# A change to a kernel

A Trainium2 kernel in raw Bass. Each change is traced through the code before it is run; then its result is given, and at the end why.

## The inputs

From the reference program:

~~~python
D_MODEL = 1024
BATCH = 1
SEQ = 512
DEPTH = 2
N_MIXERS = 4
F32 = jnp.float32
ROPE_THETA = 10000.0
DEEPNORM_ALPHA = (2.0 * DEPTH) ** 0.25
DEEPNORM_BETA = (8.0 * DEPTH) ** -0.25
LN_EPS = 1e-5
NEG_INF = -1e30
D_FF = ((8 * D_MODEL + 3 * 256 - 1) // (3 * 256)) * 256
RWKV_HEAD_DIM = 64
RWKV_HEADS = D_MODEL // RWKV_HEAD_DIM
RWKV_LORA_DECAY = 64
RWKV_LORA_ICLR = 64
RWKV_LORA_GATE = 128
RWKV_GN_EPS = 64e-5
GDN_HEAD_DIM = 128
GDN_HEADS = D_MODEL // GDN_HEAD_DIM
GDN_CONV = 4
GDN_CHUNK = 64
GDN_QKV = 3 * GDN_HEADS * GDN_HEAD_DIM
GDN_PROJ = 4 * GDN_HEADS * GDN_HEAD_DIM + 2 * GDN_HEADS
DIFF_HEADS = 8
DIFF_HEAD_DIM = D_MODEL // (2 * DIFF_HEADS)
ATTN_Q_BLOCK = 128
SWA_HEAD_DIM = 64
SWA_Q_HEADS = D_MODEL // SWA_HEAD_DIM
SWA_KV_HEADS = SWA_Q_HEADS // 8
SWA_WINDOW = 128
SWA_QKV = (SWA_Q_HEADS + 2 * SWA_KV_HEADS) * SWA_HEAD_DIM
N_MIXERS_2 = 2
SSD_D_INNER = 2 * D_MODEL
SSD_HEAD_DIM = 64
SSD_N_HEADS = SSD_D_INNER // SSD_HEAD_DIM
SSD_N_GROUPS = 4
def setup_inputs(seed=0):
    out = dict(first_inputs(seed))
    for name, value in second_inputs(seed + 1).items():
        if name != "x":
            out[name + "_2"] = value
    return out
def setup_inputs(seed=0):
    import zlib
    import numpy as np
    out = dict(_drawn_inputs(seed))
    spreads = {}
    factors = {'rwkv_w1': 5.496,
     'rwkv_w2': 5.271,
     'rwkv_a0': 3.896,
     'rwkv_gn_g': 6.497,
     'rwkv_gn_b': 7.539,
     'gdn_norm_g': 6.526,
     'ssd_conv_b_2': 3.652,
     'ssd_d_2': 8.0,
     'ssd_norm_w_2': 4.989,
     'moe_b_router_group_2': 8.0,
     'moe_b_router_expert_2': 8.0}
    for name, (base, spread) in spreads.items():
        noise = np.random.default_rng([zlib.crc32(name.encode()), seed]).standard_normal(out[name].shape)
        drawn = base * np.exp(spread * noise) if base else spread * noise
        out[name] = jnp.asarray(drawn.astype(out[name].dtype))
    for name, factor in factors.items():
        out[name] = (out[name] * factor).astype(out[name].dtype)
    return out
~~~

## The kernel

This version passes the check below. Parts that the changes do not touch are left out, as marked.

~~~python
import concourse.bass as bass
import numpy as np
from concourse import mybir
from concourse.alu_op_type import AluOpType as ALU
from contextlib import ExitStack
F32 = mybir.dt.float32
I32 = mybir.dt.int32
U32 = mybir.dt.uint32
ACT = mybir.ActivationFunctionType
AX = mybir.AxisListType
P = 128
T = 512
D = 1024
TT = T // P
DK = D // P
BANK = 512
LAYERS = 2
ALPHA = (2.0 * LAYERS) ** 0.25
LN_EPS = 1e-5
D_FF = ((8 * D + 3 * 256 - 1) // (3 * 256)) * 256
FK = D_FF // P
CH = 128
NC = T // CH
A_MU, A_W0, A_A0, A_KK, A_KA, A_RK, A_C = 0, 48, 56, 64, 72, 80, 88
# ... lines 25 to 29 left out
class Stage:
    def __init__(self, nc, name):
        self.nc, self.name, self.stack, self.sems = nc, name, ExitStack(), []
    def sb(self, name, shape, dt=F32):
        return self.stack.enter_context(self.nc.sbuf_tensor(f"{self.name}_{name}", shape, dt))
    def ps(self, name, shape, dt=F32):
        return self.stack.enter_context(self.nc.psum_tensor(f"{self.name}_{name}", shape, dt))
    def sem(self, name):
        s = self.stack.enter_context(self.nc.semaphore(f"{self.name}_{name}"))
        self.sems.append(s)
        return s
    def __enter__(self):
        return self
    def __exit__(self, kind, value, trace):
        if kind is None:
            ids = sorted(s.num for s in self.sems)
            at = 0
            while at < len(ids):
# ... lines 48 to 50 left out
                self.nc.gpsimd.sem_clear(range(ids[at], ids[to] + 1))
                at = to + 1
# ... lines 53 to 55 left out
class Chain:
    def __init__(self, eng, sem, start=0):
        self.eng, self.sem, self.n = eng, sem, start
    def __call__(self, ins):
        self.n = self.n + 1
        ins.then_inc(self.sem, 1)
        self.eng.wait_ge(self.sem, self.n)
def accumulate(nc, out, pairs):
    for i, (lhsT, rhs) in enumerate(pairs):
        last = nc.tensor.matmul(out, lhsT, rhs, start=(i == 0), stop=(i == len(pairs) - 1))
# ... lines 66 to 98 stand in the diff
                step(nc.gpsimd.memset(k.ident[:, :], 0.0))
                step(nc.gpsimd.affine_select(out=k.ident[:, :], in_=k.ident[:, :], compare_op=ALU.not_equal,
                                             fill=1.0, base=0, pattern=[[-1, P]], channel_multiplier=1))
                step(nc.gpsimd.memset(k.causal[:, :, :], 1.0))
                for i, base in enumerate((-1, 0)):
# ... lines 104 to 109 left out
                for lv in range(7):
# ... lines 111 to 113 left out
                    for base, pattern, cm in ((0, [[-2 * b, g], [0, 2 * b]], 1),
                                              (b - 1, [[2 * b, g], [0, 2 * b]], -1),
                                              (-b, [[0, g], [1, 2 * b]], 0)):
                        step(nc.gpsimd.affine_select(out=m, in_=m, compare_op=ALU.is_ge, fill=0.0, base=base,
# ... lines 118 to 220 stand in the diff
        turned, taken_a, taken_d = st.sem("turned"), st.sem("taken_by_act"), st.sem("taken_by_dve")
        with nc.Block() as block:
# ... lines 223 to 233 left out
            def take(eng, half, taken):
                for g in range(half, TT * 2, 2):
                    tt = g // 2
                    eng.wait_ge(turned, g + 1)
                    if scale is None:
                        dst = k.ut[:, half * 4:half * 4 + 4, 1 + tt * P:1 + (tt + 1) * P]
                        src = ps[:, g % 4, :].rearrange("p (m t) -> p m t", m=4)
# ... lines 241 to 254 left out
            def _(act):
                take(act, 0, taken_a)
            @block.vector
            def _(dve):
                take(dve, 1, taken_d)
class Norm:
    def __init__(self, nc, k, st, ga, g, b, turn, out):
        self.nc, self.k, self.ga, self.g, self.b, self.turn, self.out = nc, k, ga, g, b, turn, out
# ... lines 263 to 266 left out
        self.first_done, self.second_done, self.turned, self.taken = (st.sem("first_half_done"), st.sem("second_half_done"),
                                                                      st.sem("turned"), st.sem("taken"))
        self.stored, self.pool_step = st.sem("stored"), st.sem("pool_step")
# ... lines 270 to 303 left out
        step = Chain(pool, self.pool_step)
# ... lines 305 to 336 left out
def project_norm_stage(nc, k, name, h, n_k, w, ga_row, ln_g, ln_b, turn, out):
    RING, PER = 4, 2
    loads = n_k // PER
    HEAD = max(0, loads - RING)
    with Stage(nc, name) as st:
        ring = st.sb("ring", [P, RING, PER, D])
# ... lines 343 to 346 left out
        loaded = [st.sem(f"loaded{i}") for i in range(RING)]
        rows_in, used, made, dstep = st.sem("rows_in"), st.sem("used"), st.sem("made"), st.sem("dve_step")
        wv = w.rearrange("(k p) n -> p k n", p=P)
        with nc.Block() as block:
            @block.sync
            def _(sp):
                for n in range(loads):
                    if n >= RING:
                        sp.wait_ge(used, n - RING + 1)
                    sp.dma_start(ring[:, n % RING, :, :], wv[:, n * PER:(n + 1) * PER, :]).then_inc(loaded[n % RING], 16)
                norm.store(sp)
# ... lines 358 to 382 left out
            def _(act):
                act.dma_start(g[:, :], row_broadcast(ln_g)).then_inc(rows_in, 16)
                act.dma_start(b[:, :], row_broadcast(ln_b)).then_inc(rows_in, 16)
                if ga is not None:
                    act.dma_start(ga[:, :], row_broadcast(ga_row)).then_inc(rows_in, 16)
# ... lines 388 to 393 left out
            def _(dve):
                step = Chain(dve, dstep)
                dve.wait_ge(rows_in, 48 if ga is not None else 32)
                for tt in range(TT):
                    dve.wait_ge(made, tt + 1)
                    norm.vector_tile(step, tt, [y[:, tt, half, :] for half in range(2)])
            @block.gpsimd
# ... lines 401 to 407 stand in the diff
        h = outer.sb("h", [P, FK, T])
        with Stage(nc, f"ffn_in{l}") as st:
# ... lines 410 to 474 stand in the diff
RWKV_DECAY = -float(np.exp(-0.5))
def inverse_stage(nc, k, name, lt, n_items):
    LEVELS = 7
    W = 4 * P
    with Stage(nc, name) as st:
        ltm = st.sb("ltm", [P, 2, 2, W])
        src = st.sb("src", [P, 2, W])
# ... lines 482 to 489 left out
        with nc.Block() as block:
# ... lines 491 to 530 left out
            def _(act):
                with act.Fori(0, N) as i:
# ... lines 533 to 535 left out
                    for lv in range(1, LEVELS):
                        for s in range(2):
                            n = i * (2 * LEVELS) + (2 * lv + s)
                            act.wait_ge(x_made, n + 1)
                            act.activation(lx[:, s, :], px[:, s, :], ACT.Copy).then_inc(x_taken, 1)
            @block.vector
            def _(dve):
                identity = k.ident[:, :].rearrange("p (a t) -> p a t", a=1).to_broadcast([P, 4, P])
                with dve.Fori(0, N) as i:
# ... lines 545 to 558 left out
                    for s in range(2):
                        dve.wait_ge(zt_made, i * (2 * LEVELS - 2) + (2 * (LEVELS - 2) + s + 1))
# ... lines 561 to 567 stand in the diff
        kh = outer.sb("kh", [P, DK, T])
        v = outer.sb("v", [P, TT, D])
        carry = outer.sb("carry", [P, DK, NC])
        bonus = outer.sb("bonus", [P, TT, RWKV_HEADS])
        with Stage(nc, "rwkv_proj") as st:
            CW, RING = 256, 2
            ring = st.sb("ring", [P, RING, DK, CW])
# ... lines 575 to 579 left out
            ps = st.ps("ps", [P, 8, BANK])
            loaded = [st.sem(f"loaded{i}") for i in range(RING)]
            lora_in, mixed, made, taken, dstep = (st.sem("lora_in"), st.sem("mixed"), st.sem("made"), st.sem("taken"),
                                                  st.sem("dve_step"))
            with nc.Block() as block:
                @block.sync
                def _(sp):
                    n = 0
                    for i in range(3):
                        wv = p["w_rkv"][i].rearrange("(k p) n -> p k n", p=P)
# ... lines 590 to 673 left out
                st.sem("dve_step"), st.sem("sq_done"), st.sem("norm_done"), st.sem("cum_done"), st.sem("exp_done"),
# ... lines 675 to 760 left out
        with Stage(nc, "rwkv_rec") as rec:
            ITEMS, GR = NC * 4, 4
# ... lines 763 to 766 left out
            with Stage(nc, "rwkv_low") as st:
                ps = st.ps("ps", [P, 2, 2, BANK])
                zeroed, made, taken = st.sem("zeroed"), st.sem("made"), st.sem("taken")
                with nc.Block() as block:
                    @block.gpsimd
                    def _(pool):
                        nc.gpsimd.memset(lt[:, :, :], 0.0).then_inc(zeroed, 1)
                    @block.tensor
                    def _(pe):
                        for n in range(ITEMS):
# ... lines 777 to 784 left out
                            last.then_inc(made, 1)
                    @block.vector
                    def _(dve):
                        dve.wait_ge(zeroed, 1)
                        for n in range(ITEMS):
                            dve.wait_ge(made, n + 1)
# ... lines 791 to 794 left out
                            last.then_inc(taken, 1)
            inverse_stage(nc, k, "rwkv_inv", lt, ITEMS)
            with Stage(nc, "rwkv_scan") as st:
# ... lines 798 to 802 left out
                ps = st.ps("ps", [P, 8, BANK])
                names = ("zeroed", "ka_made", "ka_taken", "rb_made", "rb_taken", "tok_made", "tok_taken", "rhs_made", "rhs_taken",
# ... lines 805 to 811 stand in the diff
                        nc.gpsimd.memset(ka[:, :, :, :, :, :], 0.0).then_inc(s["zeroed"], 1)
                        nc.gpsimd.memset(state[:, :, :], 0.0).then_inc(s["zeroed"], 1)
                    @block.tensor
                    def _(pe):
                        pe.wait_ge(s["zeroed"], 3)
                        def parts(n):
# ... lines 818 to 826 left out
                        def b_by_queries_and_turned(n):
                            if n >= 1:
                                pe.wait_ge(s["rhs_taken"], n)
                            for side, pair, j, f in parts(n):
                                last = nc.tensor.matmul(ps[:, 2 + side, pair * P:(pair + 1) * P], bh[f, j, chunk(n // GR)],
                                                        ar[f, j, 1, chunk(n // GR)], start=True, stop=True)
# ... lines 833 to 838 stand in the diff
                                                               src[:, 2 * (n % GR) + pair, chunk(n // GR)], k.ident[:, :])
# ... lines 840 to 842 left out
                        for n in range(ITEMS):
# ... lines 844 to 870 left out
                            for side, pair, j, f in hs:
# ... lines 872 to 874 left out
                                nc.tensor.matmul(out, rb[:, b, q * P:(q + 1) * P], u[:, b, q, :], start=False, stop=False)
# ... lines 876 to 881 stand in the diff
                                nc.tensor.matmul(out, tok[:, b, pair, f], u[:, b, q, :], start=True, stop=False)
                                last = nc.tensor.matmul(out, tok[:, b, 2 + pair, f], v[:, c, h * HD:(h + 1) * HD], start=False, stop=True)
                            last.then_inc(s["s_made"], 1)
                    @block.scalar
                    def _(act):
                        def take_turned(n):
                            act.wait_ge(s["tok_made"], n + 1)
                            act.activation(tok[:, n % 2, :, :], ps[:, 7, :].rearrange("p (a t) -> p a t", a=4), ACT.Copy).then_inc(s["tok_taken"], 1)
                        take_turned(0)
                        for n in range(ITEMS):
                            c, g, b = n // GR, n % GR, n % 2
                            act.wait_ge(s["u_made"], n + 1)
                            act.activation(u[:, b, :, :], ps[:, 6, 0:256].rearrange("p (a t) -> p a t", a=4), ACT.Copy).then_inc(s["u_taken"], 1)
# ... lines 895 to 897 left out
                            for side in range(2):
# ... lines 899 to 904 stand in the diff
                        dve.wait_ge(s["zeroed"], 3)
# ... lines 906 to 912 left out
                        def take_b(n):
                            dve.wait_ge(s["rb_made"], n + 1)
                            for side in range(2):
# ... lines 916 to 921 stand in the diff
                            c, g, b = n // GR, n % GR, n % 2
# ... lines 923 to 933 left out
                            if scale is not None:
# ... lines 935 to 940 stand in the diff
                diff, mix = st.sb("diff", [P, 2, T]), ar[:, :, 0, :]
                sg = st.sb("sg", [P, T])
                gng, gnb = st.sb("gng", [P, D]), st.sb("gnb", [P, D])
# ... lines 944 to 946 left out
                gate = st.ps("gate", [P, 2, BANK])
# ... lines 948 to 955 left out
                rows = lambda ap: ap.rearrange("p (a n) -> p a n", a=1).to_broadcast([P, TT, D])
# ... lines 957 to 1032 left out
def conv_projection_stage(nc, k, name, w_in, col0, n_tiles, dst, taps, tok_w, tok_dst, small_w, small_dst, bias=None):
    CW, RING = 256, 3
    chunks = [w_in[:, col0 + c * CW:col0 + (c + 1) * CW] for c in range(n_tiles * P // CW)]
# ... lines 1036 to 1041 left out
        ring = st.sb("ring", [P, RING, DK, CW])
# ... lines 1043 to 1045 left out
        ps = st.ps("ps", [P, 7, BANK])
        pss = st.ps("pss", [P, TT, NS])
        loaded = [st.sem(f"loaded{i}") for i in range(RING)]
        small_in, made, raw_done, conv_done, silu_done, tok_taken, zeroed, dstep, small_made, small_taken = (
            st.sem(n) for n in ("small_in", "made", "raw_done", "conv_done", "silu_done", "tok_taken", "zeroed", "dve_step",
                                "small_made", "small_taken"))
# ... lines 1052 to 1126 left out
    def __init__(self, st, name, shape):
        self.e = st.sb(f"{name}_e", shape)
        self.abs_done, self.ln_done, self.mid = st.sem("abs_done"), st.sem("ln_done"), st.sem("exp_mid")
    def vector(self, nc, dve, step, x):
        nc.vector.scalar_tensor_tensor(self.e[:, :, :], x, -1.0, x, ALU.mult, ALU.max).then_inc(self.abs_done, 1)
        dve.wait_ge(self.ln_done, 1)
        step(nc.vector.tensor_scalar(x, x, 0.0, None, ALU.max))
        step(nc.vector.tensor_tensor(x, x, self.e[:, :, :], ALU.add))
    def scalar(self, act):
        act.wait_ge(self.abs_done, 1)
        act.activation(self.e[:, :, :], self.e[:, :, :], ACT.Exp, scale=-1.0).then_inc(self.mid, 1)
        act.wait_ge(self.mid, 1)
        act.activation(self.e[:, :, :], self.e[:, :, :], ACT.Ln, bias=1.0).then_inc(self.ln_done, 1)
def transpose_stage(nc, k, name, jobs):
    with Stage(nc, name) as st:
        ps = st.ps("ps", [P, 4, BANK])
        made, taken_a, taken_d = st.sem("made"), st.sem("taken_by_act"), st.sem("taken_by_dve")
# ... lines 1144 to 1153 left out
            def _(act):
                for n in range(0, len(jobs), 2):
                    act.wait_ge(made, n + 1)
                    act.activation(jobs[n][1], ps[:, n % 4, :].rearrange("p (a t) -> p a t", a=4), ACT.Copy).then_inc(taken_a, 1)
            @block.vector
            def _(dve):
                for n in range(1, len(jobs), 2):
                    dve.wait_ge(made, n + 1)
                    nc.vector.tensor_copy(jobs[n][1], ps[:, n % 4, :].rearrange("p (a t) -> p a t", a=4)).then_inc(taken_d, 1)
def gdn_stages(nc, k, a, ga_row, ln_g, ln_b, turn, out):
    H, HW = GDN_HEADS, P
    w_in = a["gdn_w_in"][0]
    with Stage(nc, "gdn") as outer:
# ... lines 1167 to 1189 left out
                    def _(sp):
                        sp.dma_start(dt_row[:, :], row_broadcast(a["gdn_dt_bias"][0])).then_inc(s["rows_in"], 16)
                        sp.dma_start(alog_row[:, :], row_broadcast(a["gdn_a_log"][0])).then_inc(s["rows_in"], 16)
                        sp.wait_ge(s["rows_in"], 32)
# ... lines 1194 to 1247 left out
        with Stage(nc, "gdn_rec") as rec:
            ITEMS = NC * 2
# ... lines 1250 to 1254 left out
                ps = st.ps("ps", [P, 2, 4, BANK])
# ... lines 1256 to 1272 left out
                    def _(act):
                        for n in range(ITEMS):
                            act.wait_ge(s["arg_done"], n + 1)
                            act.activation(dec[:, n % 2, :, :], dec[:, n % 2, :, :], ACT.Exp).then_inc(s["exp_done"], 1)
# ... lines 1277 to 1305 left out
                            nc.vector.tensor_tensor(lt[:, n, :], lt[:, n, :], ps[:, b, 3, :], ALU.mult).then_inc(s["taken"], 1)
# ... lines 1307 to 1311 left out
                ps = st.ps("ps", [P, 6, 4, P])
# ... lines 1313 to 1317 left out
                    def _(pool):
                        nc.gpsimd.memset(state[:, :, :], 0.0).then_inc(s["zeroed"], 1)
# ... lines 1320 to 1404 left out
        rows_in, var_done, root_done, dstep = st.sem("rows_in"), st.sem("var_done"), st.sem("root_done"), st.sem("dve_step")
# ... lines 1406 to 1411 left out
            def _(sp):
                sp.dma_start(gr[:, :], row_broadcast(g_row)).then_inc(rows_in, 16)
                sp.wait_ge(rows_in, 16)
            @block.scalar
            def _(act):
                act.wait_ge(var_done, 1)
                act.activation(ss[:, :], ss[:, :], ACT.Sqrt).then_inc(root_done, 1)
# ... lines 1419 to 1437 left out
    w_in = a["ssd_w_in_2"][0]
# ... lines 1439 to 1457 left out
                sums = st.ps("sums", [P, 2, TT, H])
# ... lines 1459 to 1462 left out
                    def _(sp):
                        sp.dma_start(dt_row[:, :], row_broadcast(a["ssd_dt_bias_2"][0])).then_inc(s["rows_in"], 16)
                        sp.dma_start(alog_row[:, :], row_broadcast(a["ssd_a_log_2"][0])).then_inc(s["rows_in"], 16)
                        sp.dma_start(d_row[:, :], row_broadcast(a["ssd_d_2"][0])).then_inc(s["rows_in"], 16)
                        sp.wait_ge(s["rows_in"], 48)
# ... lines 1468 to 1502 left out
                ps = st.ps("ps", [P, 6, BANK])
# ... lines 1504 to 1558 left out
                    def _(act):
                        for n in range(NC * G):
                            act.wait_ge(s["arg_done"], n + 1)
                            act.activation(dec[:, n % 2, :, :], dec[:, n % 2, :, :], ACT.Exp).then_inc(s["exp_done"], 1)
# ... lines 1563 to 1610 left out
def attention_stages(nc, k, a, ln_g, ln_b, turn, out):
# ... lines 1612 to 1614 left out
    with Stage(nc, "att") as outer:
# ... lines 1616 to 1624 left out
                loaded, dstep, ready, done = st.sem("loaded"), st.sem("dve_step"), st.sem("ready"), st.sem("done")
# ... lines 1626 to 1633 left out
                    def _(sp):
                        sp.dma_start(pos_i[:, :], a["positions_2"][0].rearrange("(j r) -> j r", r=R)).then_inc(loaded, 16)
                        sp.wait_ge(loaded, 16)
# ... lines 1637 to 1657 left out
                    def _(act):
                        act.wait_ge(ready, 1)
                        act.activation(sin[:, :, :], sin[:, :, :], ACT.Sin).then_inc(done, 1)
                        act.activation(cos[:, :, :], cos[:, :, :], ACT.Sin).then_inc(done, 1)
            with Stage(nc, "att_proj") as st:
                RING, CB = 2, 3 * G
                ring = st.sb("ring", [P, RING, DK, HB])
                t1, t2 = st.sb("t1", [P, 2, H, ROPE_HALF]), st.sb("t2", [P, 2, H, ROPE_HALF])
                ps = st.ps("ps", [P, 8, BANK])
                loaded = [st.sem(f"loaded{i}") for i in range(RING)]
                made, taken, dstep = st.sem("made"), st.sem("taken"), st.sem("dve_step")
                with nc.Block() as block:
                    @block.sync
                    def _(sp):
                        for n in range(CB):
                            if n >= RING:
                                sp.wait_ge(made, R * (n - RING + 1))
                            sp.dma_start(ring[:, n % RING, :, :], w_qkv[:, n * HB:(n + 1) * HB].rearrange("(k p) n -> p k n", p=P)).then_inc(loaded[n % RING], 16)
# ... lines 1676 to 1711 left out
        with Stage(nc, "att_core") as st:
# ... lines 1713 to 1725 left out
            ITEMS = R * H
# ... lines 1727 to 1905 left out
                def _(act):
                    act.wait_ge(s["exp_asked"], 1)
                    act.activation(eg[:, :, :], eg[:, :, :], ACT.Exp).then_inc(s["exp_done"], 1)
                    act.wait_ge(s["exp_asked"], 2)
                    act.activation(ew[:, :], ew[:, :], ACT.Exp).then_inc(s["exp_done"], 1)
# ... lines 1911 to 2009 left out
                              st.ps("py", [P, 2, HALF]))
            x_in, gu_in, d_in, stored = ([st.sem(f"{n}{b}") for b in range(2)] for n in ("x_in", "gu_in", "d_in", "stored"))
# ... lines 2012 to 2100 left out
                def _(pool):
                    more = pairs_after_first(pool)
                    for b in range(2):
                        pool.wait_ge(stored[b], 32 * more + 32)
# ... lines 2105 to 2113 left out
                        nc.vector.tensor_tensor(h[:, b, :], hs[:, b, :], pg[:, b, 1, 0:HH], ALU.mult).then_inc(s["h_done"], 1)
# ... lines 2115 to 2131 left out
                def _(sp):
                    sp.dma_start(g[:, :], row_broadcast(a["ln_g_2"][l, 1])).then_inc(rows_in, 16)
                    sp.dma_start(b[:, :], row_broadcast(a["ln_b_2"][l, 1])).then_inc(rows_in, 16)
                    norm.store(sp)
# ... lines 2136 to 2144 left out
                def _(pe):
                    for tt in range(TT if turn is not None else 0):
                        if tt >= 2:
                            pe.wait_ge(norm.taken, (tt - 1) * 2)
                        norm.tensor_tile(pe, tt, ps[:, tt % 2, :, :])
                @block.scalar
                def _(act):
                    for tt in range(TT):
                        norm.scalar_tile(act, tt)
                        norm.take(act, tt, ps[:, tt % 2, :, :])
# ... lines 2155 to 2163 left out
def program(nc, a, out):
    ga_dram = nc.dram_tensor("ga_rows", (LAYERS, 2, D), F32).ap()
    r8 = lambda v: v.rearrange("(t p) -> t p", p=P)
    with ExitStack() as stack:
        sb = lambda name, shape, dt=F32: stack.enter_context(nc.sbuf_tensor(name, shape, dt))
        k = Kept()
        k.x = sb("x_tok", [P, TT, D])
        k.ut = sb("ut", [P, DK, T + 1])
        k.ident, k.ones, k.per_head = sb("ident", [P, P]), sb("ones", [P, P]), sb("per_head", [P, P])
# ... lines 2173 to 2194 stand in the diff
        moe_stages(nc, k, a, 1, *after(7))
class Kept:
# ... lines 2197 to 2213 left out
~~~

## The check

Each version is built for the chip and then run in the instruction-level simulator with its race detector on. The run must end, and the outputs must be finite and agree with the reference within bounds. A version can fail by a data race, a semaphore race, a deadlock, NaN or inf, wrong values, a read of memory that it has not written, or a refusal by the build. The simulator fills memory that was never written with NaN and refuses most reads of bytes that still belong to an earlier tile.

## Change 1, to the kernel above

~~~diff
--- before.py
+++ after.py
@@ -66,33 +66,142 @@
     return last
 def row_broadcast(ap):
     return ap.rearrange("(a n) -> a n", a=1).to_broadcast([P, ap.shape[0]])
-def constants_stage(nc, k, tables, x):
+class Ada:
+    CW = 512
+    CHUNKS = 6 * D // CW
+    ROW = (4, 5, 10, 11)
+    def __init__(self, nc, k, st, ada_w, ada_b, ga_dram, chunks, sums, per=4):
+        self.nc, self.k, self.ga_dram, self.chunks, self.sums = nc, k, ga_dram, chunks, sums
+        self.half = self.CW // 2
+        self.w = [ada_w[l].rearrange("(k p) n -> p k n", p=P) for l in range(LAYERS)]
+        self.b = ada_b
+        self.per, self.parts = per, DK // per
+        self.ring = st.sb("ada_ring", [P, 2, per, self.CW])
+        self.acc, self.bias, self.row = st.sb("ada_acc", [P, self.CW]), st.sb("ada_bias", [P, self.CW]), st.sb("ada_row", [1, self.CW])
+        self.loaded = [st.sem(f"ada_loaded{i}") for i in range(2)]
+        self.bias_in, self.zeroed, self.freed, self.step_done = (st.sem("ada_bias_in"), st.sem("ada_zeroed"), st.sem("ada_freed"),
+                                                                 st.sem("ada_step"))
+        self.acc_done, self.summed, self.taken, self.stored = (st.sem("ada_acc_done"), st.sem("ada_summed"), st.sem("ada_taken"),
+                                                               st.sem("ada_stored"))
+        self.rows = 0
+        self.steps = 0
+    def load(self, sp, n):
+        l, c = self.chunks[n]
+        cols = slice(c * self.CW, (c + 1) * self.CW)
+        if n:
+            sp.wait_ge(self.acc_done, n)
+        else:
+            sp.wait_ge(self.zeroed, 1)
+        sp.dma_start(self.bias[0:1, :], self.b[l:l + 1, cols]).then_inc(self.bias_in, 16)
+        for i in range(self.parts):
+            at = n * self.parts + i
+            if at >= 2:
+                sp.wait_ge(self.freed, at - 1)
+            sp.dma_start(self.ring[:, at % 2, :, :], self.w[l][:, i * self.per:(i + 1) * self.per, cols]).then_inc(self.loaded[at % 2], 16)
+    def clear(self, dve):
+        self.nc.vector.memset(self.bias[:, :], 0.0).then_inc(self.zeroed, 1)
+    def vector(self, dve, n):
+        nc = self.nc
+        dve.wait_ge(self.bias_in, 16 * (n + 1))
+        if n:
+            dve.wait_ge(self.summed, n)
+        for i in range(self.parts):
+            at = n * self.parts + i
+            dve.wait_ge(self.loaded[at % 2], 16 * (at // 2 + 1))
+            for q in range(self.per):
+                kt = i * self.per + q
+                ins = nc.vector.scalar_tensor_tensor(self.acc[:, :], self.ring[:, at % 2, q, :], self.k.cond[:, kt:kt + 1],
+                                                     self.acc[:, :] if kt else self.bias[:, :], ALU.mult, ALU.add)
+                if kt < DK - 1:
+                    ins.then_inc(self.step_done, 1)
+                    self.steps += 1
+                    dve.wait_ge(self.step_done, self.steps)
+                else:
+                    ins.then_inc(self.acc_done, 1)
+                    dve.wait_ge(self.acc_done, n + 1)
+            dve.sem_inc(self.freed, 1)
+    def tensor(self, pe, n):
+        nc = self.nc
+        pe.wait_ge(self.acc_done, n + 1)
+        if n:
+            pe.wait_ge(self.taken, n)
+        if self.chunks[n][1] in self.ROW:
+            for i, s in enumerate(self.sums):
+                last = nc.tensor.matmul(s[0:1, 0:self.half], self.k.ones[:, 0:1], self.acc[:, i * self.half:(i + 1) * self.half],
+                                        start=True, stop=True)
+        else:
+            for m in range(self.CW // P):
+                last = nc.tensor.matmul(self.sums[0][:, m:m + 1], self.acc[:, m * P:(m + 1) * P], self.k.ones[:, 0:1], start=True, stop=True)
+        last.then_inc(self.summed, 1)
+    def scalar(self, act, n):
+        l, c = self.chunks[n]
+        act.wait_ge(self.summed, n + 1)
+        if c in self.ROW:
+            if self.rows:
+                act.wait_ge(self.stored, 16 * self.rows)
+            for i, s in enumerate(self.sums):
+                last = act.activation(self.row[0:1, i * self.half:(i + 1) * self.half], s[0:1, 0:self.half], ACT.Copy, bias=1.0)
+            last.then_inc(self.taken, 1)
+            act.wait_ge(self.taken, n + 1)
+            at = (c % 2) * self.CW
+            act.dma_start(self.ga_dram[l, c // 6, at:at + self.CW].rearrange("(a n) -> a n", a=1), self.row[0:1, :]).then_inc(self.stored, 16)
+            self.rows += 1
+        else:
+            part = (c // 6) * 2 + (c % 6) // 2
+            act.activation(self.k.modc[:, l, part, (c % 2) * 4:(c % 2) * 4 + 4], self.sums[0][:, 0:4], ACT.Copy,
+                           bias=float(part % 2)).then_inc(self.taken, 1)
+    def end(self, act):
+        if self.rows:
+            act.wait_ge(self.stored, 16 * self.rows)
+def ada_sums(st):
+    ps = st.ps("ada_sums", [P, BANK])
+    return [ps[:, i * BANK // 2:(i + 1) * BANK // 2] for i in range(2)]
+def start_stage(nc, k, tables, x, ada_w, ada_b, ga_dram, chunks):
     with Stage(nc, "const") as st:
         rows = [st.sb(f"rows{i}", [P, P]) for i in range(3)]
+        sig = st.sb("sig", [P, DK])
         turned = st.ps("turned", [P, 3, BANK])
-        loaded, ready, turned_done = st.sem("loaded"), st.sem("pool_step"), st.sem("turned_done")
-        ones_done, copied, x_in = st.sem("ones_done"), st.sem("copied"), st.sem("x_in")
+        ada = Ada(nc, k, st, ada_w, ada_b, ga_dram, chunks, ada_sums(st))
+        loaded = [st.sem(f"loaded{i}") for i in range(3)]
+        ready, turned_done = st.sem("pool_step"), st.sem("turned_done")
+        ones_done, copied, x_in, sig_done, cond_done = (st.sem("ones_done"), st.sem("copied"), st.sem("x_in"), st.sem("sig_done"),
+                                                        st.sem("cond_done"))
         with nc.Block() as block:
             @block.sync
             def _(sp):
-                n = 0
                 for i, parts in enumerate(tables):
                     at = 0
                     for part in parts:
-                        sp.dma_start(rows[i][at:at + part.shape[0], :], part).then_inc(loaded, 16)
+                        sp.dma_start(rows[i][at:at + part.shape[0], :], part).then_inc(loaded[i], 16)
                         at += part.shape[0]
-                        n += 1
+                    if i == 0:
+                        ada.load(sp, 0)
+                for n in range(1, len(chunks)):
+                    ada.load(sp, n)
                 sp.dma_start(k.x[:, :, :], x.rearrange("(t p) n -> p t n", p=P)).then_inc(x_in, 16)
-                sp.wait_ge(loaded, 16 * n)
                 sp.wait_ge(x_in, 16)
             @block.vector
             def _(dve):
+                ada.clear(dve)
                 nc.vector.memset(k.ones[:, :], 1.0).then_inc(ones_done, 1)
                 nc.vector.memset(k.ut[:, :, 0:1], 0.0).then_inc(ones_done, 1)
                 for i, (dst, parts) in enumerate(zip((k.cola, k.colb, k.colc), tables)):
                     n = sum(p.shape[0] for p in parts)
                     dve.wait_ge(turned_done, i + 1)
                     nc.vector.tensor_copy(dst[:, 0:n], turned[:, i, 0:n]).then_inc(copied, 1)
+                    if i == 0:
+                        dve.wait_ge(sig_done, 1)
+                        nc.vector.tensor_tensor(k.cond[:, :], sig[:, :], k.cola[:, A_C:A_C + DK], ALU.mult).then_inc(cond_done, 1)
+                        dve.wait_ge(cond_done, 1)
+                for n in range(len(chunks)):
+                    ada.vector(dve, n)
+            @block.scalar
+            def _(act):
+                act.wait_ge(copied, 1)
+                act.activation(sig[:, :], k.cola[:, A_C:A_C + DK], ACT.Sigmoid).then_inc(sig_done, 1)
+                for n in range(len(chunks)):
+                    ada.scalar(act, n)
+                ada.end(act)
             @block.gpsimd
             def _(pool):
                 step = Chain(pool, ready)
@@ -118,103 +227,14 @@
                                                      pattern=pattern, channel_multiplier=cm))
             @block.tensor
             def _(pe):
-                n = 0
                 pe.wait_ge(ready, 2)
                 for i, parts in enumerate(tables):
-                    pe.wait_ge(loaded, 16 * sum(len(t) for t in tables))
+                    pe.wait_ge(loaded[i], 16 * len(parts))
                     n = sum(p.shape[0] for p in parts)
                     nc.tensor.transpose(turned[:, i, 0:n], rows[i][0:n, :], k.ident[0:n, 0:n]).then_inc(turned_done, 1)
-def ada_stage(nc, k, ada_w, ada_b, ga_dram):
-    CW = 512
-    CHUNKS = 6 * D // CW
-    RING = 3
-    with Stage(nc, "ada") as st:
-        ring = st.sb("ring", [P, RING, DK, CW])
-        bias = st.sb("bias", [P, 6 * D])
-        acc = st.sb("acc", [P, 2, CW])
-        cond = st.sb("cond", [P, DK])
-        sig = st.sb("sig", [P, DK])
-        gate = st.sb("gate", [1, 2, CW])
-        sums = st.ps("sums", [P, 2, BANK])
-        loaded = [st.sem(f"loaded{i}") for i in range(RING)]
-        bias_in, freed, cond_done, zeroed = st.sem("bias_in"), st.sem("freed"), st.sem("cond_done"), st.sem("zeroed")
-        acc_done, summed, taken, stored, dstep = (st.sem("acc_done"), st.sem("summed"), st.sem("taken"),
-                                                  st.sem("stored"), st.sem("dve_step"))
-        bias_used = st.sem("bias_used")
-        ROW = (4, 5, 10, 11)
-        with nc.Block() as block:
-            @block.sync
-            def _(sp):
-                sp.wait_ge(zeroed, 1)
-                for l in range(LAYERS):
-                    if l:
-                        sp.wait_ge(bias_used, l)
-                    sp.dma_start(bias[0:1, :], ada_b[l:l + 1, :]).then_inc(bias_in, 16)
-                    w = ada_w[l].rearrange("(k p) n -> p k n", p=P)
-                    for c in range(CHUNKS):
-                        n = l * CHUNKS + c
-                        if n >= RING:
-                            sp.wait_ge(freed, n - RING + 1)
-                        sp.dma_start(ring[:, n % RING, :, :], w[:, :, c * CW:(c + 1) * CW]).then_inc(loaded[n % RING], 16)
-            @block.scalar
-            def _(act):
-                act.activation(sig[:, :], k.cola[:, A_C:A_C + DK], ACT.Sigmoid).then_inc(cond_done, 1)
-                act.wait_ge(cond_done, 1)
-                r = 0
-                for l in range(LAYERS):
-                    for c in range(CHUNKS):
-                        n = l * CHUNKS + c
-                        act.wait_ge(summed, n + 1)
-                        if c in ROW:
-                            if r:
-                                act.wait_ge(stored, 16 * r)
-                            act.activation(gate[0:1, r % 2, :], sums[0:1, n % 2, :], ACT.Copy, bias=1.0).then_inc(taken, 1)
-                            act.wait_ge(taken, n + 1)
-                            act.dma_start(ga_dram[l, c // 6, (c % 2) * CW:(c % 2 + 1) * CW].rearrange("(a n) -> a n", a=1),
-                                          gate[0:1, r % 2, :]).then_inc(stored, 16)
-                            r += 1
-                        else:
-                            part = (c // 6) * 2 + (c % 6) // 2
-                            act.activation(k.modc[:, l, part, (c % 2) * 4:(c % 2) * 4 + 4], sums[:, n % 2, 0:4],
-                                           ACT.Copy, bias=float(part % 2)).then_inc(taken, 1)
-                act.wait_ge(stored, 16 * r)
-            @block.vector
-            def _(dve):
-                nc.vector.memset(bias[:, :], 0.0).then_inc(zeroed, 1)
-                step = Chain(dve, dstep)
-                dve.wait_ge(cond_done, 1)
-                step(nc.vector.tensor_tensor(cond[:, :], sig[:, :], k.cola[:, A_C:A_C + DK], ALU.mult))
-                for l in range(LAYERS):
-                    dve.wait_ge(bias_in, 16 * (l + 1))
-                    for c in range(CHUNKS):
-                        n = l * CHUNKS + c
-                        a = acc[:, n % 2, :]
-                        if n >= 2:
-                            dve.wait_ge(summed, n - 1)
-                        dve.wait_ge(loaded[n % RING], 16 * (n // RING + 1))
-                        for kt in range(DK):
-                            src = bias[:, c * CW:(c + 1) * CW] if kt == 0 else a
-                            ins = nc.vector.scalar_tensor_tensor(a, ring[:, n % RING, kt, :], cond[:, kt:kt + 1], src,
-                                                                 ALU.mult, ALU.add)
-                            if kt < DK - 1:
-                                step(ins)
-                        ins.then_inc(acc_done, 1)
-                        dve.wait_ge(acc_done, n + 1)
-                        dve.sem_inc(freed, 1)
-                    dve.sem_inc(bias_used, 1)
-            @block.tensor
-            def _(pe):
-                for n in range(LAYERS * CHUNKS):
-                    pe.wait_ge(acc_done, n + 1)
-                    if n >= 2:
-                        pe.wait_ge(taken, n - 1)
-                    if n % CHUNKS in ROW:
-                        last = nc.tensor.matmul(sums[0:1, n % 2, :], k.ones[:, 0:1], acc[:, n % 2, :], start=True, stop=True)
-                    else:
-                        for m in range(4):
-                            last = nc.tensor.matmul(sums[:, n % 2, m:m + 1], acc[:, n % 2, m * P:(m + 1) * P],
-                                                    k.ones[:, 0:1], start=True, stop=True)
-                    last.then_inc(summed, 1)
+                pe.wait_ge(ones_done, 2)
+                for n in range(len(chunks)):
+                    ada.tensor(pe, n)
 def turn_stage(nc, k, name, scale=None, shift=None):
     with Stage(nc, name) as st:
         ps = st.ps("ps", [P, 4, BANK])
@@ -401,7 +421,7 @@
             def _(pool):
                 pool.wait_ge(rows_in, 48 if ga is not None else 32)
                 norm.pool(pool)
-def ffn_stages(nc, k, l, w_in, w_out, ga_row, ln_g, ln_b, turn, out):
+def ffn_stages(nc, k, l, w_in, w_out, ga_row, ln_g, ln_b, turn, out, ada_args):
     CW = 256
     CHUNKS = D_FF // CW
     with Stage(nc, f"ffn{l}") as outer:
@@ -410,65 +430,58 @@
             ring = st.sb("ring", [P, 2, 2, DK, CW])
             act_out = st.sb("act_out", [P, 2, T])
             ps = st.ps("ps", [P, 2, 2, BANK])
+            adas = len(ada_args[-1])
+            ada = Ada(nc, k, st, *ada_args, ada_sums(st)) if adas else None
             loaded = [st.sem(f"loaded{i}") for i in range(2)]
             made, silu_done, h_done = st.sem("made"), st.sem("silu_done"), st.sem("h_done")
             wv = w_in.rearrange("(k p) (two n) -> p two k n", p=P, two=2)
             with nc.Block() as block:
                 @block.sync
                 def _(sp):
-                    def load(c, slot):
+                    for c in range(CHUNKS):
+                        slot = c % 2
+                        if c >= 2:
+                            sp.wait_ge(made, 2 * (c - 1))
                         for side in range(2):
-                            sp.dma_start(ring[:, slot, side, :, :], wv[:, side, :, bass.ds(c * CW, CW)]).then_inc(loaded[slot], 16)
-                    load(0, 0)
-                    load(1, 1)
-                    with sp.Fori(1, CHUNKS // 2) as i:
-                        for slot in range(2):
-                            sp.wait_ge(made, 4 * i + 2 * slot - 2)
-                            load(2 * i + slot, slot)
-                    sp.wait_ge(made, 2 * (CHUNKS - 2))
-                    load(CHUNKS - 1, 0)
+                            sp.dma_start(ring[:, slot, side, :, :], wv[:, side, :, c * CW:(c + 1) * CW]).then_inc(loaded[slot], 16)
+                        for n in range(max(0, 2 * c - 2), min(adas, 2 * c)):
+                            ada.load(sp, n)
                 @block.tensor
                 def _(pe):
-                    def tile(f, slot, m, first=False):
-                        if not first:
+                    for f in range(FK):
+                        c, m = f // 2, f % 2
+                        if m == 0:
+                            pe.wait_ge(loaded[c % 2], 32 * (c // 2 + 1))
+                        if f >= 2:
                             pe.wait_ge(h_done, f - 1)
                         for side in range(2):
                             last = accumulate(nc, ps[:, m, side, :],
-                                              [(ring[:, slot, side, kk, m * P:(m + 1) * P], k.ut[:, kk, 1:T + 1]) for kk in range(DK)])
+                                              [(ring[:, c % 2, side, kk, m * P:(m + 1) * P], k.ut[:, kk, 1:T + 1]) for kk in range(DK)])
                         last.then_inc(made, 1)
-                    def chunk(c, slot, first=False):
-                        for m in range(2):
-                            tile(2 * c + m, slot, m, first)
-                    pe.wait_ge(loaded[0], 32)
-                    chunk(0, 0, True)
-                    pe.wait_ge(loaded[1], 32)
-                    chunk(1, 1)
-                    with pe.Fori(1, CHUNKS // 2) as i:
-                        for slot in range(2):
-                            pe.wait_ge(loaded[slot], 32 * i + 32)
-                            chunk(2 * i + slot, slot)
-                    pe.wait_ge(loaded[0], 32 * (CHUNKS // 2 + 1))
-                    chunk(CHUNKS - 1, 0)
+                        if 1 <= f <= adas:
+                            ada.tensor(pe, f - 1)
                 @block.scalar
                 def _(act):
-                    def tile(f, m, first=False):
-                        if not first:
+                    for f in range(FK):
+                        m = f % 2
+                        if f >= 2:
                             act.wait_ge(h_done, f - 1)
                         act.wait_ge(made, f + 1)
                         act.activation(act_out[:, m, :], ps[:, m, 0, :], ACT.Silu).then_inc(silu_done, 1)
-                    tile(0, 0, True)
-                    tile(1, 1, True)
-                    with act.Fori(1, FK // 2) as i:
-                        for m in range(2):
-                            tile(2 * i + m, m)
+                        if 1 <= f <= adas:
+                            ada.scalar(act, f - 1)
+                    if adas:
+                        ada.end(act)
                 @block.vector
                 def _(dve):
-                    with dve.Fori(0, FK // 2) as i:
-                        for m in range(2):
-                            f = 2 * i + m
-                            dve.wait_ge(silu_done, f + 1)
-                            nc.vector.tensor_tensor(h[:, bass.ds(f, 1), :], act_out[:, m:m + 1, :], ps[:, m, 1:2, :],
-                                                    ALU.mult).then_inc(h_done, 1)
+                    if adas:
+                        ada.clear(dve)
+                    for f in range(FK):
+                        m = f % 2
+                        dve.wait_ge(silu_done, f + 1)
+                        nc.vector.tensor_tensor(h[:, f, :], act_out[:, m, :], ps[:, m, 1, :], ALU.mult).then_inc(h_done, 1)
+                        if f < adas:
+                            ada.vector(dve, f)
         project_norm_stage(nc, k, f"ffn_out{l}", h, FK, w_out, ga_row, ln_g, ln_b, turn, out)
 RWKV_HEADS, HD = 16, 64
 RWKV_GN_EPS = 64e-5
@@ -561,7 +574,7 @@
                         nc.vector.tensor_tensor(lt[:, bass.ds(2 * i + s, 1), :], tt_[:, s:s + 1, :], pzt[:, s:s + 1, :],
                                                 ALU.add).then_inc(joined, 1)
                     dve.wait_ge(joined, (2 * LEVELS + 2) * i + (2 * LEVELS + 2))
-def rwkv_stages(nc, k, p, ga_row, ln_g, ln_b, gn_g_row, gn_b_row, turn, out):
+def rwkv_stages(nc, k, p, ga_row, ln_g, ln_b, gn_g_row, gn_b_row, turn, out, ada_args):
     with Stage(nc, "rwkv") as outer:
         ar = outer.sb("ar", [P, DK, 2, T])
         bh = outer.sb("bh", [P, DK, T])
@@ -805,7 +818,13 @@
                          "u_made", "u_taken", "y_made", "y_taken", "s_made", "s_taken", "dve_step")
                 s = {n: st.sem(n) for n in names}
                 p2 = lambda ap: ap.rearrange("p (h n) -> p h n", h=2)
+                adas = len(ada_args[-1])
+                ada = Ada(nc, k, st, *ada_args, [ps[:, 7, i * 256:(i + 1) * 256] for i in range(2)], per=2)
                 with nc.Block() as block:
+                    @block.sync
+                    def _(sp):
+                        for n in range(adas):
+                            ada.load(sp, n)
                     @block.gpsimd
                     def _(pool):
                         nc.gpsimd.memset(rb[:, :, :], 0.0).then_inc(s["zeroed"], 1)
@@ -833,6 +852,8 @@
                             last.then_inc(s["rb_made"], 1)
                             if n >= 1:
                                 pe.wait_ge(s["tok_taken"], n)
+                            if n >= 3:
+                                pe.wait_ge(ada.taken, min(n - 2, adas))
                             for pair in range(2):
                                 for w, src in enumerate((bh, kh)):
                                     last = nc.tensor.transpose(ps[:, 7, (2 * w + pair) * P:(2 * w + pair + 1) * P],
@@ -876,6 +897,9 @@
                                 last = nc.tensor.matmul(out, ar[f, j, 1, chunk(c)], state[f, j, :], start=False, stop=True)
                             last.then_inc(s["y_made"], 1)
                             pe.wait_ge(s["tok_taken"], n + 1)
+                            if 1 <= n <= adas:
+                                pe.wait_ge(s["tok_taken"], n + 2)
+                                ada.tensor(pe, n - 1)
                             for side, pair, j, f in hs:
                                 h, q = 2 * j + side, side * 2 + pair
                                 out = ps[f, 6, 256 + pair * HD:256 + (pair + 1) * HD]
@@ -899,6 +923,9 @@
                                 dst = y[:, c, g * 256:(g + 1) * 256].rearrange("p (a s n) -> p s a n", a=2, s=2)[:, side, :, :]
                                 last = act.activation(dst, p2(ps[:, 4 + side, 0:2 * HD]), ACT.Copy)
                             last.then_inc(s["y_taken"], 1)
+                            if 1 <= n <= adas:
+                                ada.scalar(act, n - 1)
+                        ada.end(act)
                     @block.vector
                     def _(dve):
                         step = Chain(dve, s["dve_step"])
@@ -916,6 +943,7 @@
                                 last = nc.vector.copy_predicated(p2(rb[:, n % 2, side * 2 * P:(side + 1) * 2 * P]),
                                                                  mask[:, 1:2, :].to_broadcast([P, 2, P]), p2(ps[:, 2 + side, 0:2 * P]))
                             last.then_inc(s["rb_taken"], 1)
+                        ada.clear(dve)
                         take_keys(0)
                         take_b(0)
                         for n in range(ITEMS):
@@ -935,6 +963,8 @@
                                 nc.vector.tensor_tensor(sl, sl, scale, ALU.mult).then_inc(s["s_taken"], 1)
                             else:
                                 nc.vector.tensor_copy(sl, sl).then_inc(s["s_taken"], 1)
+                            if n < adas:
+                                ada.vector(dve, n)
             with Stage(nc, "rwkv_out") as st:
                 CWG = 2
                 g1, g2 = st.sb("g1", [P, DK, P]), st.sb("g2", [P, D])
@@ -2173,22 +2203,25 @@
         k.causal, k.level = sb("causal", [P, 2, P]), sb("level", [P, 7, P])
         k.cola, k.colb, k.colc = sb("cola", [P, A_ROWS]), sb("colb", [P, CONV * QKV_TILES]), sb("colc", [P, 5 * SSD_TILES])
         k.modc = sb("modc", [P, LAYERS, 4, DK])
+        k.cond = sb("cond", [P, DK])
         table_a = [a["rwkv_mu"][0].rearrange("i (t p) -> (i t) p", p=P)] + [r8(a[n][0]) for n in ("rwkv_w0", "rwkv_a0", "rwkv_k_k", "rwkv_k_a")] \
             + [a["rwkv_r_k"][0].rearrange("(t a) n -> t (a n)", a=2), a["c"].rearrange("a (t p) -> (a t) p", p=P)]
         table_b = [a["gdn_conv"][0].rearrange("k (t p) -> (k t) p", p=P)]
         table_c = [a["ssd_conv_w_2"][0].rearrange("k (t p) -> (k t) p", p=P), r8(a["ssd_conv_b_2"][0])]
-        constants_stage(nc, k, [table_a, table_b, table_c], a["x"][0])
-        ada_stage(nc, k, a["ada_w"], a["ada_b"], ga_dram)
+        ada = lambda chunks: (a["ada_w"], a["ada_b"], ga_dram, chunks)
+        start_stage(nc, k, [table_a, table_b, table_c], a["x"][0], *ada([(0, c) for c in range(4)]))
         mod = lambda l, part: k.modc[:, l, part, :]
         turns = [(mod(l, 2 * i + 1), mod(l, 2 * i)) for l in range(LAYERS) for i in range(2)] + 4 * [(None, None)]
         def after(n):
             return (turns[n + 1], None) if n + 1 < len(turns) else (None, out[0])
         turn_stage(nc, k, "turn0", *turns[0])
         p = {n: a["rwkv_" + n][0] for n in ("w_rkv", "w1", "w2", "a1", "a2", "g1", "g2", "w_out")}
-        rwkv_stages(nc, k, p, ga_dram[0, 0], a["ln_g"][0, 0], a["ln_b"][0, 0], a["rwkv_gn_g"][0], a["rwkv_gn_b"][0], *after(0))
-        ffn_stages(nc, k, 0, a["ffn_w_in"][0], a["ffn_w_out"][0], ga_dram[0, 1], a["ln_g"][0, 1], a["ln_b"][0, 1], *after(1))
+        rwkv_stages(nc, k, p, ga_dram[0, 0], a["ln_g"][0, 0], a["ln_b"][0, 0], a["rwkv_gn_g"][0], a["rwkv_gn_b"][0], *after(0),
+                    ada([(0, c) for c in range(4, 10)]))
+        ffn_stages(nc, k, 0, a["ffn_w_in"][0], a["ffn_w_out"][0], ga_dram[0, 1], a["ln_g"][0, 1], a["ln_b"][0, 1], *after(1),
+                   ada([(0, c) for c in (10, 11)] + [(1, c) for c in range(Ada.CHUNKS)]))
         gdn_stages(nc, k, a, ga_dram[1, 0], a["ln_g"][1, 0], a["ln_b"][1, 0], *after(2))
-        ffn_stages(nc, k, 1, a["ffn_w_in"][1], a["ffn_w_out"][1], ga_dram[1, 1], a["ln_g"][1, 1], a["ln_b"][1, 1], *after(3))
+        ffn_stages(nc, k, 1, a["ffn_w_in"][1], a["ffn_w_out"][1], ga_dram[1, 1], a["ln_g"][1, 1], a["ln_b"][1, 1], *after(3), ada([]))
         ssd_stages(nc, k, a, a["ln_g_2"][0, 0], a["ln_b_2"][0, 0], *after(4))
         moe_stages(nc, k, a, 0, *after(5))
         attention_stages(nc, k, a, a["ln_g_2"][1, 0], a["ln_b_2"][1, 0], *after(6))
~~~

### Trace

1. Hunks, in order.
- New class `Ada`: SBUF `ring` [P,2,per,512], `acc`, `bias` [P,512], `row` [1,512]; semaphores `loaded[0..1]`, `bias_in`, `zeroed`, `freed`, `step_done`, `acc_done`, `summed`, `taken`, `stored`. `ada_sums` is one PSUM bank in two halves.
- `start_stage`: one `loaded[i]` per table, `sig`, persistent `k.cond`, Ada on chunks (0,0..3).
- `ada_stage` removed; PE gains `wait_ge(ones_done, 2)` and `ada.tensor`.
- `ffn_stages`: `Fori` loops unrolled; Ada with 14 chunks in layer 0, none in layer 1.
- `rwkv_scan`: Ada on chunks (0,4..9), `per=2`, sums in `ps[:, 7]`, shared with the `tok` transposes.
- `program`: chunk lists, `k.cond`.

2. Ada ring, per=4, parts=2. Load `at` waits `freed >= at-1`. At at=2 it needs freed 1, given after part 0. DVE waits `loaded[at%2] >= 16*(at//2+1)`; each slot has one DMA in flight. Can `dve.sem_inc(self.freed, 1)` fire before the reads finish? Every `scalar_tensor_tensor` is followed by a wait on `step_done` or `acc_done`, so the last read of the slot is complete. With per=2, parts=4, at=4n+i follows the same formulas; at=23 waits freed 22 and loaded[1] 192, the twelfth DMA of that slot.

3. `bias`, `acc`, sums. The bias DMA n waits `acc_done >= n`, which follows the kt=0 read of chunk n-1 and DVE's wait on `bias_in >= 16n`; the first waits `zeroed`. The write of `acc` waits `summed >= n`. PE waits `taken >= n` before overwriting the sums. All matmuls are `start=True, stop=True`, so clearing the bank's written bits loses nothing. `row` is rewritten after `stored >= 16*rows`. `act.wait_ge(self.taken, n + 1)` is met only by the last activation of chunk n, one increment per chunk. The first of the two row activations has no increment; the DMA relies on it being done when the second completes. The Trainium skill (PSUM page) states that the ScalarE queue is strict FIFO, which leaves this as a small risk, not a closed proof.

4. `start_stage` order. SP: table a, `ada.load(0)` (waits only `zeroed`; at=0,1 wait nothing), tables b, c, then load(1) waiting `acc_done >= 1`. DVE: clear, memsets, copy 0, `sig_done`, `k.cond`, copies 1 and 2, then `vector(0)`. Tables b and c are issued before load(1), so no cycle forms. The removed `sp.wait_ge(loaded, 16 * n)` is covered by PE's waits on each `loaded[i]`. `k.ones` is read after `ones_done >= 2`. PSUM: `turned` 3 banks plus 1. ACT reads of the sums bank and DVE reads of `turned` are in different banks.

5. Producers before consumers. `turn0` needs modc[0, parts 0,1]: c=0..3 give part 0,0,1,1, made in `start_stage`. `ga_dram[0,0]` (c=4,5) and parts 2,3 (c=6..9 give 2,2,3,3) are made in `rwkv_scan`; the norm stage using them comes later in lines left out. `ga_dram[0,1]` (c=10,11) is made in `ffn_in0`, before `ffn_out0`, as is all of layer 1. `ada.end` waits for the stores in each block.

6. FFN counts. FK=22, CHUNKS=11. Load c waits `made >= 2(c-1)`: c=2 needs made 2, tiles 0 and 1 of slot 0. c=10 needs 18, and chunk 8 ends with tile 17. Ada loads: c=1 gives n=0,1; c=7 gives 12,13; c=8 gives range(14,14), empty. All 14 are covered.

7. FFN cycle test. SP after chunk 1: load(0), then load(1) waits `acc_done >= 1`; `vector(0)` runs after h(0), needing only tile 0. load(1) at=2,3 needs freed from `vector(0)`. At c=2: load(3) waits `acc_done >= 3`; `vector(2)` follows h(2) (chunk 1, loaded) and `summed >= 2`, issued after tile 2. In general load(2c-1) needs `vector(2c-2)`, thus tile 2c-2 of chunk c-1, already loaded. PE tile f waits `h_done >= f-1`; `tensor(f-1)` waits `taken >= f-1` from `scalar(f-2)`, issued after silu(f-1). No cycle. PSUM is 4+1 banks; the SBUF growth is 16+2+2+2 = 22 KiB on ring 32, act_out 4, h 44, small next to the limit.

8. Bank 7 in the scan, write after `tok` read. At item n PE waits `tok_taken >= n+2`, so the copy of tok n+1 is done. This needs `b_by_queries_and_turned(n+1)` issued earlier in PE's item n and `take_turned(n+1)` in ACT's item n. Both calls lie in left-out lines (840-870, 895-897). ACT's gap at 895-897 sits after the `u` copy and before the `y` copy; the printed `take_turned(0)` prologue fits a lookahead call there. The PE placement is not shown.

9. Bank 7, transposes after the sums are read. `tensor(n-1)` runs in item n; the next transposes printed as index n+2 wait `ada.taken >= min(m-2, adas)` with m=n+2, that is `taken >= n`, the read of chunk n-1. m=3 needs 1; m=8 needs 6; m=15 needs 6. m=2 is issued in item 1 before `tensor(0)` and has been copied by then. `scalar(n-1)` stands at the end of ACT's item n, waiting `summed >= n`, and does not depend on PE's item n+1. The readers of bank 7 are both on ACT.

10. Scan cycle test. `tensor(n-1)` needs `acc_done >= n`; `vector(n-1)` follows DVE's `s_taken` of item n-1, which needs `s_made` n-1, issued before. `vector(n)` needs `summed >= n`, issued in item n before `s_made`. Does PE's item n+1 need DVE work queued behind `vector(n)`? `vector(n)` needs only loads and `summed >= n`, both independent of item n+1. `ada.clear` writes only `bias`.

11. SBUF in the scan. Persistent: x 16, ut 16, constants about 8 KiB. Outer: ar 32, bh 16, kh 16, v 16, 80 KiB. `lt` with 16 items of 4·P floats is 32 KiB; y, ka, rb, tok, u, state shapes are left out. Known sum is about 152 KiB, and Ada adds 8+6 = 14 KiB. The total cannot be formed; the remaining room before about 208 KiB is near 42 KiB for the unseen tensors, with `y` alone likely 16 KiB. This stays open.

12. Operand legality. `scalar_tensor_tensor` has both inputs starting at partition 0; the matmul shapes [128,1]ᵀ×[128,256] into partition 0 and `ACT.Copy` with an immediate bias read PSUM on ACT, which may read it. `k.cond` is written before DVE's wait on `cond_done`.

13. Weighing. No printed line gives a certain fault. The riskiest access is the Ada matmul into `ps[:, 7]`, closed by `pe.wait_ge(s["tok_taken"], n + 2)` before it and `pe.wait_ge(ada.taken, min(n - 2, adas))` after it. Remaining risks, by order met: SBUF space in the scan at build, a deadlock if the lookahead sits elsewhere, the row DMA. The forecast is a pass.

Verdict before the run: it passes the check (chance of passing: 66 in 100).

### Result

The version passed the check.

## Why change 1 passed

A near version failed with a data race:

~~~text
PsumBankConflict: PSUM bank conflict (core 0): Activation READ(rwkv_scan_ps) and the earlier PE WRITE(rwkv_scan_ps) both use PSUM bank 4, partitions 0-31, and nothing orders them: the earlier instruction is PE instruction #1696 and engine Activation is only synchronized with PE instructions through #1687.
Prior Instruction I-2512 :  PE Matmult wait:S[rwkv_scan_ada_acc_done]>=1 out=[dt.float32@rwkv_scan_ps_set+2304:[[4096, 1], [1, 256]]] in=[dt.float32@rwkv_scan_ada_acc_set:[[512, 128], [1, 256]], dt.float32@ones_set:[[128, 128], [1, 1]]] start_tensor_calc=True stop_tensor_calc=True tile_size=(128, 32) tile_position=(0, 0) 
[cut]
~~~

From that version to this one:

~~~diff
--- before.py
+++ after.py
@@ -445,8 +445,6 @@
                         for side in range(2):
                             sp.dma_start(ring[:, slot, side, :, :], wv[:, side, :, c * CW:(c + 1) * CW]).then_inc(loaded[slot], 16)
-                @block.gpsimd
-                def _(pool):
-                    for n in range(adas):
-                        ada.load(pool, n)
+                        for n in range(max(0, 2 * c - 2), min(adas, 2 * c)):
+                            ada.load(sp, n)
                 @block.tensor
                 def _(pe):
@@ -822,5 +820,5 @@
                 p2 = lambda ap: ap.rearrange("p (h n) -> p h n", h=2)
                 adas = len(ada_args[-1])
-                ada = Ada(nc, k, st, *ada_args, [ps[:, 4 + i, 256:512] for i in range(2)], per=2)
+                ada = Ada(nc, k, st, *ada_args, [ps[:, 7, i * 256:(i + 1) * 256] for i in range(2)], per=2)
                 with nc.Block() as block:
                     @block.sync
@@ -855,4 +853,6 @@
                             if n >= 1:
                                 pe.wait_ge(s["tok_taken"], n)
+                            if n >= 3:
+                                pe.wait_ge(ada.taken, min(n - 2, adas))
                             for pair in range(2):
                                 for w, src in enumerate((bh, kh)):
@@ -898,4 +898,7 @@
                             last.then_inc(s["y_made"], 1)
                             pe.wait_ge(s["tok_taken"], n + 1)
+                            if 1 <= n <= adas:
+                                pe.wait_ge(s["tok_taken"], n + 2)
+                                ada.tensor(pe, n - 1)
                             for side, pair, j, f in hs:
                                 h, q = 2 * j + side, side * 2 + pair
@@ -904,6 +907,4 @@
                                 last = nc.tensor.matmul(out, tok[:, b, 2 + pair, f], v[:, c, h * HD:(h + 1) * HD], start=False, stop=True)
                             last.then_inc(s["s_made"], 1)
-                            if 1 <= n <= adas:
-                                ada.tensor(pe, n - 1)
                     @block.scalar
                     def _(act):
~~~

The risk is the PSUM home of the Ada sums in `rwkv_scan`. The Trainium skill (PSUM — Partial Sum Buffer) states that two engines on one bank and quadrant collide even at disjoint columns, and the message applies the same rule.

The near version used `ps[:, 4 + i, 256:512]`. I-2512 writes at offset 2304 = 4·512 + 256, that is bank 4, partition 0, 256 columns, and waits on `ada_acc_done>=1`, so it is a row matmul of `ada.tensor(pe, 0)`. The reader is likely the `y` copy from `ps[:, 4 + side, 0:2 * HD]`. ACT was synchronized with PE only through #1687, and the matmul is #1696. Before the change no Ada matmul ran in `rwkv_scan`.

This version puts the sums in bank 7, whose printed readers are all on ACT, and orders both directions:
- `pe.wait_ge(s["tok_taken"], n + 2)` holds the Ada matmul of item n until the `tok` copy n+1 is done.
- `pe.wait_ge(ada.taken, min(n - 2, adas))` holds the next transposes until the sums are read; index 3 needs 1, and index 8 onward needs 6.
- ACT reads the sums only after `summed >= n + 1`.

Bank 7 without these two waits was not run.

The trace in hindsight. Steps 8 and 9 decided it, naming both bank 7 waits.

Steps 8 to 10 rested on left-out lines for where the lookahead calls stand. Step 5 did so for the norm stage, and step 11 guessed the shape of `lt`.

The result settles two doubts: the scan stage fits in SBUF, since the build accepted it, and the lookahead placement gave no deadlock in the simulator. The row DMA of step 3 waits only on the second activation; the race detector accepted it, which settles nothing about the chip.

To carry over. When a change lends part of a PSUM bank to a new matmul, list every engine that touches that bank and quadrant, disjoint columns included. Find one wait ordering the new write after the earlier reads, and another ordering the next write after the new reads.
